# A change to a kernel

A Trainium2 kernel in Tile. Each change is traced through the code before it is run; then its result is given, and at the end why.

## The inputs

From the reference program:

~~~python
D_MODEL = 2048
BATCH = 1
SEQ = 256
DEPTH = 1
LRU_WIDTH = D_MODEL
LRU_HEADS = 16
LRU_HEAD_DIM = LRU_WIDTH // LRU_HEADS
CONV_W = 4
LRU_C = 8.0
HEAD_DIM = 128
N_Q_HEADS = 16
N_KV_HEADS = 4
GQA_GROUP = N_Q_HEADS // N_KV_HEADS
WINDOW = 128
ATTN_WIDTH = N_Q_HEADS * HEAD_DIM
KV_WIDTH = N_KV_HEADS * HEAD_DIM
N_BRANCHES = 2
C_IN = 2 * LRU_WIDTH + ATTN_WIDTH + 2 * KV_WIDTH + N_BRANCHES * D_MODEL
SPLITS = tuple(np.cumsum([LRU_WIDTH, LRU_WIDTH, ATTN_WIDTH, KV_WIDTH, KV_WIDTH]).tolist())
FFN_HIDDEN = int(math.ceil(8 * D_MODEL / 3 / 256) * 256)
N_MOD = 6
EPS = 1e-6
kernel_name = "hybrid_rglru_swa_sink_adaln_block"
_drawn_inputs = setup_inputs
def setup_inputs(seed: int = 0) -> dict:
    key = jax.random.key(seed)
    ks = jax.random.split(key, 24)
    f32 = jnp.float32
    def nrm(k, shape, scale):
        return jax.random.normal(k, shape, f32) * scale
    a0 = jax.random.uniform(ks[11], (DEPTH, LRU_WIDTH), f32, 0.9, 0.999)
    p0 = a0 ** (1.0 / LRU_C)
    lru_lambda = jnp.log(p0) - jnp.log1p(-p0)
    return {
        "x": nrm(ks[0], (BATCH, SEQ, D_MODEL), 1.0),
        "c": nrm(ks[1], (BATCH, D_MODEL), 1.0),
        "ada_w": nrm(ks[2], (DEPTH, D_MODEL, N_MOD * D_MODEL), D_MODEL ** -0.5),
        "ada_b": nrm(ks[3], (DEPTH, N_MOD * D_MODEL), 0.01),
        "norm1_g": 1.0 + nrm(ks[4], (DEPTH, D_MODEL), 0.02),
        "w_in": nrm(ks[5], (DEPTH, D_MODEL, C_IN), D_MODEL ** -0.5),
        "b_in": nrm(ks[6], (DEPTH, C_IN), 0.01),
        "conv_w": nrm(ks[7], (DEPTH, CONV_W, LRU_WIDTH), CONV_W ** -0.5),
        "conv_b": nrm(ks[8], (DEPTH, LRU_WIDTH), 0.01),
        "lru_wa": nrm(ks[9], (DEPTH, LRU_HEADS, LRU_HEAD_DIM, LRU_HEAD_DIM), LRU_HEAD_DIM ** -0.5),
        "lru_ba": nrm(ks[10], (DEPTH, LRU_WIDTH), 0.01),
        "lru_wx": nrm(ks[12], (DEPTH, LRU_HEADS, LRU_HEAD_DIM, LRU_HEAD_DIM), LRU_HEAD_DIM ** -0.5),
        "lru_bx": nrm(ks[13], (DEPTH, LRU_WIDTH), 0.01),
        "lru_lambda": lru_lambda,
        "sinks": nrm(ks[14], (DEPTH, N_Q_HEADS), 0.5),
        "w_lru_out": nrm(ks[15], (DEPTH, LRU_WIDTH, D_MODEL), LRU_WIDTH ** -0.5),
        "w_attn_out": nrm(ks[16], (DEPTH, ATTN_WIDTH, D_MODEL), ATTN_WIDTH ** -0.5),
        "w_o": nrm(ks[17], (DEPTH, D_MODEL, D_MODEL), D_MODEL ** -0.5),
        "norm2_g": 1.0 + nrm(ks[18], (DEPTH, D_MODEL), 0.02),
        "w_ffn_in": nrm(ks[19], (DEPTH, D_MODEL, 2 * FFN_HIDDEN), D_MODEL ** -0.5),
        "w_ffn_out": nrm(ks[20], (DEPTH, FFN_HIDDEN, D_MODEL), FFN_HIDDEN ** -0.5),
        "final_g": 1.0 + nrm(ks[21], (D_MODEL,), 0.02),
    }
def setup_inputs(seed=0):
    import zlib
    import numpy as np
    out = dict(_drawn_inputs(seed))
    spreads = {}
    factors = {'ada_b': 2.782,
     'norm1_g': 4.259,
     'b_in': 4.816,
     'conv_b': 5.821,
     'lru_ba': 40.35,
     'lru_bx': 27.97,
     'sinks': 7.97,
     'norm2_g': 4.583,
     'final_g': 7.701}
    for name, (base, spread) in spreads.items():
        noise = np.random.default_rng([zlib.crc32(name.encode()), seed]).standard_normal(out[name].shape)
        drawn = base * np.exp(spread * noise) if base else spread * noise
        out[name] = __import__('jax').numpy.asarray(drawn.astype(out[name].dtype))
    for name, factor in factors.items():
        out[name] = (out[name] * factor).astype(out[name].dtype)
    return out
~~~

## The kernel

This version passes the check below. Parts that the changes do not touch are left out, as marked.

~~~python
import math
from contextlib import ExitStack
import concourse.bass as bass
import concourse.tile as tile
from concourse import mybir
from concourse.masks import make_identity
from concourse._compat import with_exitstack
F32 = mybir.dt.float32
F32R = mybir.dt.float32r
AF = mybir.ActivationFunctionType
ALU = mybir.AluOpType
AX = mybir.AxisListType
PSUM = bass.MemoryType.PSUM
P = 128
D = 2048
S = 256
NK = D // P
# ... lines 18 to 22 left out
CH = 1024
# ... lines 24 to 26 left out
V_CB = V_CW + 64
V_BA, V_BX, V_LAM = V_CB + 16, V_CB + 32, V_CB + 48
V_ADA = V_CB + 64
V_SINK = V_ADA + 96
# ... lines 31 to 38 stand in the diff
N_PIECES, N_F, K_FIRST = 3, 4, 2
H_0 = 2.0
H_US = 0.07
AHEAD_T = 2.5
SLACK = (2.0, 2.0, 3.0)
# ... lines 44 to 47 left out
SEVEN = tuple(range(6, 36, 4))
SEVEN_1, SLAB_7 = (4, 6, 10, 12), 1
SLAB_G = 4
# ... lines 51 to 57 stand in the diff
    ctx: ExitStack, tc, vecs, x_t, x_r, ada_k, ada_t, w_in, bv_row, bm_row, lru_w, w_lru, w_att, w_o,
    w_f1, w_f2a, w_f2d, w_f2b, w_f2c, fg_row, out,
):
    nc = tc.nc
# ... lines 62 to 71 stand in the diff
        used["b4"] -= b4
        used["m"] -= m
    def b4(name, dt=F32, shape=(4, S)):
        used["b4"] += 1
        return bp.tile([P, *shape], dt, tag="b4", name=name)
    def h_tiles(name):
        ts = [bp.tile([P, 2, 2, S], F32R, tag="b4", name=f"{name}{i}") for i in range(N_H)]
        return [[ts[kt // 2][:, kt % 2, i, :] for i in range(2)] for kt in range(NK)]
    def sum_bank(name):
        return ps.tile([P, 512], F32, tag="bank", name=name)
    def wtile(name):
        return ps.tile([P, 2, S], F32, tag="bank", name=name)
    def mtile(name):
        used["m"] += 1
# ... lines 86 to 88 left out
    def rows(t):
        return slice(t * P, (t + 1) * P)
    def early_root():
        nc.scalar.activation(sp.tile([P, 1], F32, tag="st", name="early"), eps_t, AF.Sqrt)
    vec = const.tile([P, NV], F32, name="vec")
    nc.sync.dma_start(vec, vecs)
    def load_x(name):
        ts = []
        for q in range(4):
            t = b4(f"{name}{q}")
            nc.sync.dma_start(t, x_t[:, 4 * q:4 * q + 4, :])
            ts.append(t)
# ... lines 101 to 111 left out
    def keep_warm(n, of_w=False):
        warm = in_rows_of(wtile("warm")) if of_w else mtile("warm")
        for _ in range(n):
            nc.tensor.matmul(warm[:, 0:P], lhsT=ones, rhs=ones, start=True, stop=True)
        free(m=0 if of_w else 1)
    keep_warm(N_WARM[0])
# ... lines 118 to 126 stand in the diff
            crow_of(i).rearrange("p (j n) -> p j n", n=P), ident.unsqueeze(1).broadcast_to([P, 4, P]),
            cact[:, 4 * i:4 * i + 4].unsqueeze(2).broadcast_to([P, 4, P]), op=ALU.mult,
        )
        c_ps.append(mtile(f"c_ps{i}"))
# ... lines 131 to 140 left out
    def c_rows(a, b):
        for i in range(a, b):
            nc.vector.tensor_copy(crow_of(i), c_ps[i])
            free(m=1)
# ... lines 145 to 159 left out
    clock = {"pe": 0.0, "dve": 0.0, "act": 0.0, "dma": 0.0, "slack": SLACK[0]}
    def charge(dve=0.0, act=0.0):
        clock["dve"] = max(clock["dve"], clock["pe"]) + dve
        clock["act"] = max(clock["act"], clock["pe"]) + act
    def load_time(cols):
        clock["dma"] = max(clock["dma"], clock["pe"]) + cols * T_DMA
        return clock["dma"] + 2
    posts = []
    streams = []
    sides = []
    def run_posts():
        for g in list(posts):
            try:
                charge(*next(g))
            except StopIteration:
                posts.remove(g)
    class Side:
        def __init__(self, gen, most=1):
            self.gen, self.most = gen, most
            self.cost = next(gen)
        def fits(self):
            c = self.cost
            return all(n == 0 or used[k] + n <= room[k] for k, n in zip(("b4", "m"), c[2:4])) and (len(c) < 5 or c[4]())
        def advance(self, force=False):
            if self.cost is None or not (force or self.fits()):
                return False
            charge(*self.cost[:2])
            self.cost = next(self.gen, None)
            return True
        def finish_to(self, there):
            while not there():
                assert self.advance(True)
        def finish(self, meanwhile):
            while self.cost is not None:
                if not self.advance():
                    clock["pe"] += 1
                    meanwhile()
# ... lines 197 to 208 left out
        def __init__(self, src, cols, mm, post=None, keep=False, weight=1, used=None, before=()):
# ... lines 210 to 212 left out
    items = []
    live = {}
    at = {"fill": 0, "add": 0, "load": 0, "made": 0, "hi": 0, "lo": 0}
# ... lines 216 to 221 left out
    def do_load(i):
        src, cols = items[i].src, items[i].cols
# ... lines 224 to 226 left out
        raw = wp.tile([P, CH], F32, tag="raw", name=f"raw{i}", bufs=AHEAD - 1)
        cs = items[i].used
        nc.sync.dma_start(raw[:, cs], src)
        live[i] = [raw, None, None, load_time(cs.stop - cs.start)]
# ... lines 231 to 246 left out
        live[i][1], live[i][3] = hi, clock["act"]
# ... lines 248 to 253 left out
        raw, hi = live[i][0], live[i][1]
# ... lines 255 to 257 left out
        live[i][2], live[i][3] = lo, clock["dve"]
# ... lines 259 to 262 left out
    def step(i):
        it = items[i]
        if not items[min(i + N_LO, len(items)) - 1].keep:
            run_posts()
        upto("load", do_load, i + AHEAD)
        upto("made", do_made, i + N_MADE)
        upto("hi", do_hi, i + N_HI)
        upto("lo", do_lo, i + N_LO)
        if items[min(i + N_LO, len(items)) - 1].keep:
# ... lines 272 to 276 left out
        for h in streams:
            h.fetch()
        _, hi, lo, t = live.pop(i)
        clock["pe"] = max(clock["pe"], t)
        end = clock["pe"] + it.cols * T_PE * it.weight
        it.mm(hi, lo)
        run_sides(end)
        clock["pe"] = end
        if it.post is not None:
            posts.append(it.post())
# ... lines 287 to 290 left out
        nc.tensor.matmul(ps, lhsT=lh, rhs=rh, start=start, stop=False, skip_group_check=True)
        nc.tensor.matmul(ps, lhsT=lh, rhs=rl, start=False, stop=False, skip_group_check=True)
        nc.tensor.matmul(ps, lhsT=ll, rhs=rh, start=False, stop=stop, skip_group_check=True)
    def add_slab(slab, name, act, k0, k1, post, in_rows=False, before=None, late=0):
        banks = []
        def products(a, b):
            def go(hi, lo):
                if a == k0 + late and before is not None:
                    before()
                if a == k0:
                    banks.extend(wtile(f"{name}_{k0}_{i}") for i in range(2))
# ... lines 302 to 304 left out
                for kt, f in parts:
# ... lines 306 to 308 left out
                    if in_rows:
                        w = (hi[:, c0:c0 + 512], lo[:, c0:c0 + 512])
                        mm3(banks[f].rearrange("p j n -> p (j n)"), (ah[:, rows(f)], al[:, rows(f)]), w, first, last)
# ... lines 312 to 315 left out
        for a in range(k0, k1, 2):
            b = min(a + 2, k1)
            items.append(Item(
# ... lines 319 to 321 left out
    def seven(loads, block, by_k, act, bank, begin, end, post=None):
        got = {}
        where = {(k, n): (k, n * 512) if by_k else (n, k * 512) for k in range(2) for n in range(2)}
        def products(*jobs):
            def go(hi, lo):
                for a, c0, to in jobs:
                    shared = to in "pqru"
                    w = [h[:, c0:c0 + 512] for h in (hi, lo)]
# ... lines 330 to 336 stand in the diff
            for j in range(2):
                nc.gpsimd.dma_start(got["x"][:, j * 512:(j + 1) * 512], block(j, j), accum_op=ALU.add)
        def first(i):
            return got["x"], 0
        def second(i):
# ... lines 342 to 348 stand in the diff
        plain = ((0, (0, 0), "p"), (1, (1, 0), "00"), (6, (1, 1), "01"))
        for l in range(2):
            jobs = [(a, where[kn][1], to) for a, kn, to in plain if where[kn][0] == l]
            cs = [where[kn][1] for _, kn, _ in plain if where[kn][0] == l]
            used = (min(cs), max(cs) + 512)
            items.append(Item(
                loads[l][:, slice(*used)], CH, products(*jobs), weight=0.25 * len(jobs), used=used,
            ))
        items.append(Item(first, CH, products((3, 0, "r"), (5, 512, "u")), weight=0.5))
        items[-1].sums = fill, add
        items.append(Item(second, CH, products((4, 0, "q"), (2, 512, "10")), post, weight=0.5))
    def sums_of(to, a11, a12, a21, a22):
        s1, s2, s3, s4 = (to[:, i, :] for i in range(SUMS))
        nc.vector.tensor_tensor(s1, a21, a22, op=ALU.subtract)
        nc.vector.tensor_tensor(s3, a11, a21, op=ALU.subtract)
# ... lines 364 to 424 stand in the diff
    def x_norm(kt, n):
        x = xT[kt // 4][:, kt % 4:kt % 4 + n, :]
        nc.vector.tensor_tensor(x, x, rx.unsqueeze(1).broadcast_to([P, n, S]), op=ALU.mult)
        normed.update(range(kt, kt + n))
    hx = {}
    def h_f32(kt):
        tj = hx[kt] = sp.tile([P, S], F32, tag="t2", name=f"hx{kt}")
        nc.scalar.activation(
            tj, xT[kt // 4][:, kt % 4, :], AF.Identity, bias=modc[:, 0, kt:kt + 1], scale=modc[:, 1, kt:kt + 1],
# ... lines 434 to 437 left out
    def modulated():
        for kt in range(2):
# ... lines 440 to 448 left out
        for kt in range(2, NK):
# ... lines 450 to 458 left out
        free(b4=4)
# ... lines 460 to 463 left out
    def start_post(i, s, last):
        def post(banks):
# ... lines 466 to 474 left out
            if i == 0 and s == SL_V:
                free(b4=1)
            if not last:
                return
            if s != SL_V:
                for j in range(4):
                    for t in range(2):
                        nc.tensor.transpose(banks[j // 2][:, j % 2, rows(t)], a[:, t, j * P:(j + 1) * P], ident)
                for j in range(4):
                    v = V_BIN + 4 * s + j
                    nc.scalar.activation(acc[s][:, j, :], banks[j // 2][:, j % 2, :], AF.Identity, bias=vec[:, v:v + 1])
                yield 0, 1.7
            ready.add(s)
        return post
    def piece_ready(i):
# ... lines 490 to 496 stand in the diff
    def load_bias():
        bvb.append(b4("bvb", F32, (512,)))
        nc.sync.dma_start(bvb[0], bv_row.partition_broadcast(P))
    class First:
# ... lines 501 to 508 left out
        def products(self, kt, n):
            if kt == 0:
                self.banks.append([
                    wtile(f"w{n}_{i}") if n < 2 else mtile(f"w{n}_{i}").rearrange("p (j n) -> p j n", n=S)
                    for i in range(2)
                ])
            for t in range(2):
                nc.tensor.matmul(
                    in_rows_of(self.banks[n][t]), lhsT=hx[kt][:, rows(t)], rhs=self.w[kt, n],
                    start=kt == 0, stop=kt == K_FIRST - 1, skip_group_check=True,
                )
            if n % 2:
                free(b4=1)
        def post(self, n):
            for _ in start_post(0, self.slabs[n], False)(self.banks[n]):
                pass
            if n > 1:
                free(m=2)
    def cuts():
        ends, t = [[0] * len(START)], 0.0
        for i in range(N_PIECES):
            row = []
            for n, k0 in enumerate(ends[-1]):
                k1 = K_FIRST if i == 0 and n < N_F else k0 + 1
                while not (i == 0 and n < N_F) and k1 < NK and k1 + 1 <= H_0 + H_US * (t + (k1 - k0) * T_PE * 512):
# ... lines 534 to 536 left out
                row.append(k1)
            ends.append(row)
# ... lines 539 to 547 left out
            )
    gate_d = {m: dp.tile([NK, P], F32, name=f"gate_d{m}") for m in (2, 5)}
    def ada_to(*ms):
# ... lines 551 to 557 stand in the diff
        nc.tensor.transpose(ps[0:NK, 0:P], modc[:, m, :], ident)
        row = sp.tile([P, S], F32, tag="t2", name=f"g{m}_row")
        nc.scalar.copy(row[0:NK, 0:P], ps[0:NK, 0:P])
        free(m=1)
# ... lines 562 to 566 left out
    def decay(_):
        lam = vec[:, V_LAM:V_LAM + NK]
# ... lines 569 to 575 left out
        nc.scalar.activation(z_, z_, AF.Exp, scale=-1.0)
# ... lines 577 to 592 left out
        nc.vector.tensor_scalar(psp, psp, 8.0, None, op0=ALU.mult)
        ready.add("decay")
    y_hi, y_lo = {}, {}
# ... lines 596 to 602 stand in the diff
            yield 1.3, 0
            h = 4 * g + j
            cw = lambda k: vec[:, V_CW + 16 * k + h:V_CW + 16 * k + h + 1]
            nc.vector.tensor_scalar(
                uc[:, j, :], u[:, j, :], cw(3), vec[:, V_CB + h:V_CB + h + 1], op0=ALU.mult, op1=ALU.add
            )
            for k in range(3):
                d = 3 - k
                nc.vector.scalar_tensor_tensor(
                    uc[:, j, d:], u[:, j, :S - d], cw(k), uc[:, j, d:], op0=ALU.mult, op1=ALU.add
                )
        waiting = []
        def sigmoids():
            for ps, dst, i, vb in waiting:
                for j in range(2):
                    h = 4 * g + 2 * i + j
                    nc.scalar.activation(dst[:, 2 * i + j, :], ps[:, j, :], AF.Sigmoid, bias=vec[:, vb + h:vb + h + 1])
            waiting.clear()
            free(m=2)
        for i in range(2):
# ... lines 623 to 625 left out
            for w, dst, vb in ((0, r, V_BA), (1, ig, V_BX)):
                ps = mtile(f"lr{g}{w}{i}").rearrange("p (j n) -> p j n", n=S)
                for j in range(2):
                    nc.tensor.matmul(
                        ps[:, j, :], lhsT=lw[:, w, 2 * i + j, :], rhs=uc[:, 2 * i + j, :],
                        start=j == 0, stop=True, skip_group_check=True,
                    )
                waiting.append((ps, dst, i, vb))
        free(b4=1)
# ... lines 635 to 639 left out
        for j in range(4):
# ... lines 641 to 643 left out
            nc.scalar.activation(a[:, j, :], r[:, j, :], AF.Exp, scale=nsp[:, h:h + 1])
            nc.scalar.activation(r[:, j, :], r[:, j, :], AF.Tanh, scale=psp[:, h:h + 1])
# ... lines 646 to 659 left out
        free(b4=5)
# ... lines 661 to 666 left out
        free(b4=1)
# ... lines 668 to 681 left out
    at_hi, at_lo = {}, {}
    def attention(g):
# ... lines 684 to 688 left out
        for blk in range(2):
# ... lines 690 to 723 left out
            for j in range(4):
                nc.scalar.activation(sc[:, j, :], sc[:, j, :], AF.Exp, bias=nm[:, j:j + 1], accum_out=den[:, j:j + 1])
# ... lines 726 to 732 left out
            for kb in range(blk + 1):
# ... lines 734 to 736 left out
                pts.append(pt)
            yield 0, 0.55 * (blk + 1)
            for kb in range(blk + 1):
                pT = sp.tile([P, 512], F32, tag="t2", name=f"pT{g}{blk}{kb}")
                nc.scalar.copy(pT, pts[kb])
                pTs.append(pT)
            free(m=blk + 1)
# ... lines 744 to 748 left out
            dst = slice(blk * P, (blk + 1) * P)
            yield 0, 0.55
            nc.scalar.copy(oh[:, :, dst], pov)
            yield 0.6, 0
            nc.vector.tensor_tensor(ol[:, :, dst], pov, f32(oh[:, :, dst]), op=ALU.subtract)
            free(m=1)
        free(b4=2)
        at_hi[g], at_lo[g] = oh, ol
    def mixers(todo):
        for f, g in todo:
# ... lines 759 to 761 left out
    def load_gate_bias(s):
        def before():
            bias[s] = sp.tile([P, 512], F32, tag="bm", name=f"bm{s}", bufs=1)
            nc.sync.dma_start(bias[s], bm_row[(s - SL_GL) * 512:(s - SL_GL + 1) * 512].partition_broadcast(P))
        return before
    def gate_post(s, i, to):
        def post(banks):
            dst, b = b4(f"gate{s}", F32, (2, 512)), bias.pop(s)
            for t in range(2):
                nc.vector.tensor_tensor(dst[:, t, :], in_rows_of(banks[t]), b, op=ALU.add)
            yield 1.4, 0
            nc.scalar.activation(dst, dst, AF.Sigmoid)
            to[i] = dst
# ... lines 775 to 778 left out
            nc.vector.tensor_tensor(g[:, t, :], in_rows_of(banks[t]), g[:, t, :], op=ALU.mult)
    def lru_post(s):
        def post(banks):
# ... lines 782 to 790 stand in the diff
    def turned(rows_, name):
        pts = [mtile(f"{name}{i}").rearrange("p (j n) -> p j n", n=S) for i in range(2)]
        for j in range(4):
            for t in range(2):
                nc.tensor.transpose(pts[j // 2][:, j % 2, rows(t)], rows_[:, t, j * P:(j + 1) * P], ident)
        return pts
    def parts_of(pts, hi, lo):
# ... lines 798 to 802 left out
        free(m=2)
        yield 1.4, 0
    def att_post(s):
        def post(banks):
# ... lines 807 to 816 left out
            free(b4=2)
# ... lines 818 to 820 left out
    def of(his, los, until=None):
        def act(kt):
            g = kt // 4
            while until is not None and g not in los:
                assert until(g), (used, [x.cost for x in mix])
            while until is None and g not in los:
# ... lines 827 to 832 left out
    aact = of(at_hi, at_lo, lambda g: force(g))
# ... lines 834 to 838 left out
    def first_gate():
        gate_rows(2)
        for h in range(2):
            g1.append(b4(f"g1{h}", F32, (CH,)))
# ... lines 843 to 845 left out
    x1d = dp.tile([S, D], F32, name="x1d")
    xr, x1T, pts = [], {}, {}
    ss2 = const.tile([P, 2, 4], F32, name="ss2")
    def load_rows(s):
        def before():
# ... lines 851 to 857 stand in the diff
    def g1_of(s):
        return g1[s // 2][:, s % 2 * 512:(s % 2 + 1) * 512]
    def o_post(s):
        def post(banks):
# ... lines 862 to 872 left out
            for t in range(2):
                nc.scalar.activation(y[:, t, :], xr[s][:, t, :], AF.Square, accum_out=ss2[:, t, s:s + 1])
            keep_rows(s)
            free(b4=1)
# ... lines 877 to 881 left out
    def hold_sides():
        clock["slack"] = -1e9
        return 0, 0
    items[-2].before.append(hold_sides)
    def turn(p, of_w=False):
        pt = wtile(f"pt{p}") if of_w else mtile(f"pt{p}").rearrange("p (j n) -> p j n", n=S)
        for j in range(2):
            for t in range(2):
                c = (2 * p + j) % 4 * P
                nc.tensor.transpose(pt[:, j, rows(t)], xr[p // 2][:, t, c:c + P], ident)
        pts[p] = (pt, 0 if of_w else 1)
    def turned_copy(p, eng):
        pt, m = pts.pop(p)
        x1T[p] = b4(f"x1T{p}", F32, (2, S))
        eng(x1T[p], pt)
        free(m=m)
    h2, h_sum = {}, {}
    def second_norm(banks):
        sides[:] = [ada]
        clock["slack"] = SLACK[1]
        hh = h2["parts"] = h_tiles("h2_")
# ... lines 903 to 905 left out
        for t in range(2):
            nc.vector.tensor_tensor(y[:, t, :], in_rows_of(banks[t]), g1_of(3), op=ALU.mult)
            nc.vector.tensor_tensor(xr[3][:, t, :], xr[3][:, t, :], y[:, t, :], op=ALU.add)
            nc.scalar.activation(y[:, t, :], xr[3][:, t, :], AF.Square, accum_out=ss2[:, t, 3:4])
# ... lines 910 to 916 left out
        nc.scalar.activation(sr, sr, AF.Sqrt, bias=eps_t, scale=1.0 / D)
# ... lines 918 to 920 left out
        r2, diag = b4("r2")[:, 0, :], y[:, 0, 0:S]
        nc.vector.tensor_scalar(diag[:, rows(0)], ident, sr[:, 0:1], None, op0=ALU.mult)
# ... lines 923 to 937 left out
        def high(p):
            for j in range(2):
                kt = 2 * p + j
                nc.scalar.activation(hh[kt][0], x1T[p][:, j, :], AF.Identity, bias=modc[:, 3, kt:kt + 1])
        def low(p):
            for j in range(2):
                kt = 2 * p + j
                nc.vector.scalar_tensor_tensor(
                    hh[kt][1], x1T[p][:, j, :], modc[:, 3, kt:kt + 1], f32(hh[kt][0]),
                    op0=ALU.add, op1=ALU.subtract,
                )
        def rest():
# ... lines 950 to 957 left out
            for k in SEVEN_1:
                x = x1T[k // 2]
                for j in range(2):
                    nc.scalar.activation(x[:, j, :], x[:, j, :], AF.Identity, bias=modc[:, 3, k + j:k + j + 1])
                yield 0, 1.0
                hs = sp.tile([P, 512], F32, tag="t2", name=f"hs{k}").rearrange("p (i n) -> p i n", n=P)
                sums_of(hs, x[:, 0, rows(0)], x[:, 1, rows(0)], x[:, 0, rows(1)], x[:, 1, rows(1)])
# ... lines 965 to 980 left out
        posts.append(rest())
    f_hi, f_lo, f_sum, silu = {}, {}, {}, {}
    def h2act(kt):
        return h2["parts"][kt]
# ... lines 985 to 991 left out
    def up_f_post(s):
        def post(banks):
            sg = silu.pop(s)
# ... lines 995 to 998 left out
            pts = turned(sg, f"ft{s}_")
            yield 0, 0
            yield from f_parts(s, pts)
        return post
    def f_parts(s, pts):
        seven_ = [j for j in range(2) if 4 * s + 2 * j in SEVEN]
        if not seven_:
            fh, fl = b4(f"fh{s}", F32R), b4(f"fl{s}", F32R)
            yield from parts_of(pts, fh, fl)
            f_hi[s], f_lo[s] = fh, fl
            return
        plain_ = [j for j in range(2) if j not in seven_]
        if plain_:
            fc = b4(f"fc{s}", F32R, (2, 2, S))
            nc.scalar.copy(fc[:, 0], pts[plain_[0]])
        for j in seven_:
            fs = f_sum[4 * s + 2 * j] = b4(f"fs{s}{j}", F32, (8, P))
            nc.scalar.copy(fs[:, 0:2, :], pts[j][:, :, 0:P])
            nc.scalar.copy(fs[:, 2, :], pts[j][:, 1, P:])
        yield 0, 1.3
        if plain_:
            nc.vector.tensor_tensor(fc[:, 1], pts[plain_[0]], f32(fc[:, 0]), op=ALU.subtract)
            f_hi[s], f_lo[s] = fc[:, 0], fc[:, 1]
        for j in seven_:
            fs = f_sum[4 * s + 2 * j]
            sums_of(fs[:, 3:7, :], fs[:, 0, :], fs[:, 1, :], pts[j][:, 0, P:], fs[:, 2, :])
        free(m=2)
        yield 1.5, 0
    def add_pair(s):
        banks, v = {}, {}
        def bank(to):
            if to not in banks:
                banks[to] = sum_bank(f"f{to}_{s}")
            return banks[to]
        def plain(k, n):
            def go(hi, lo):
                for t in range(2):
                    for kt in (k, k + 1):
                        c0 = (kt - k) * 512
                        a = [h[:, rows(t)] for h in h2act(kt)]
                        mm3(bank(f"{t}{n}"), a, (hi[:, c0:c0 + 512], lo[:, c0:c0 + 512]), kt == 0, kt == NK - 1)
            return go
        def act(k):
            def of_a(a):
                if a > 2:
                    return [h_sum[k][:, h, a - 3, :] for h in range(2)]
                return [h[:, rows(a // 2)] for h in h2act(k + (a > 0))]
            return of_a
        def shared():
            for i in range(2):
                v[i] = b4(f"v{i}_{s}", F32, (2, 512))
            g, x = v[0], v[1]
            nc.scalar.copy(g[:, 0, :], banks["p"])
            yield 0, 0.6
            nc.vector.tensor_tensor(x[:, 0, :], banks["q"], g[:, 0, :], op=ALU.add)
            nc.vector.tensor_tensor(g[:, 1, :], banks["u"], x[:, 0, :], op=ALU.add)
            yield 1.3, 0
# ... lines 1056 to 1058 left out
        def gated_rows():
# ... lines 1060 to 1066 left out
            free(b4=1)
            yield 4.0, 1.4
            yield 0, 0
            pts = turned(x, f"ft{s}_")
            free(b4=1)
            yield 0, 0
            yield from f_parts(s, pts)
        start = len(items)
# ... lines 1075 to 1078 left out
        for k in [next(kinds[c]) for c in turns]:
# ... lines 1080 to 1087 left out
            for n in range(2):
                items.append(Item(loads[n], CH, plain(k, n), gated_rows if (k, n) == (others[-1], 1) else None))
        if s == SLAB_G:
            items[start + 2].before.append(all_modulations)
# ... lines 1092 to 1104 left out
    def x2_of(t, a, b):
        return fin["x2", t, a // CH][:, a % CH:(b - 1) % CH + 1]
    def g2_of(a, b):
        return fin["g2", a // CH][:, a % CH:(b - 1) % CH + 1]
    def fg_of(a, b):
        return fin["fg", a // CH][:, a % CH:(b - 1) % CH + 1]
# ... lines 1111 to 1114 left out
    def fetch(h, *what):
        def stage():
            cs = slice(h * CH, (h + 1) * CH)
            for t in what:
                if t == "fg":
                    x = fin["fg", h] = bp.tile([P, CH], F32, tag="b4", name=f"fg{h}")
                    nc.sync.dma_start(x, fg_row[cs].partition_broadcast(P))
                elif t == "g2":
                    x = fin["g2", h] = bp.tile([P, CH], F32, tag="b4", name=f"g2{h}")
                    nc.sync.dma_start(x, gate_half(5, h))
                else:
                    x = fin["x2", t, h] = bp.tile([P, CH], F32, tag="b4", name=f"x2{t}{h}")
                    nc.sync.dma_start(x, x1d[rows(t), cs])
            return 0, 0
        return stage
# ... lines 1130 to 1148 left out
    def seven_last(k, n, src):
# ... lines 1150 to 1158 left out
        def own(to):
# ... lines 1160 to 1193 left out
        free(b4=2)
# ... lines 1195 to 1197 left out
    def add_block(t, ps, c0, cols, dst=None):
# ... lines 1199 to 1201 left out
        dst = x2 if dst is None else dst
        nc.vector.tensor_tensor(dst, y, x2, op=ALU.add)
# ... lines 1204 to 1207 left out
        nc.scalar.activation(y, x2, AF.Square, accum_out=fin["ss"][:, t, n:n + 1])
# ... lines 1209 to 1246 left out
    for i, k in enumerate(range(EARLY, NH, 2)):
        items.append(Item(
            w_f2b[i], CH, out_products([(k, 2, 0), (k + 1, 2, 512)]), blocks(2, 3) if k == NH - 2 else None,
        ))
    held = []
    def root(t, ss, bias):
        r = sp.tile([P, 1], F32, tag="r3", name=f"r3{t}")
        nc.scalar.activation(r, ss, AF.Sqrt, bias=bias, scale=1.0 / D)
        return r
    def finish_first():
        for _ in residual(0, 3):
# ... lines 1258 to 1262 left out
        o, late = out[rows(0), :], x2_of(0, 1536, D)
        nc.scalar.activation(fin["x2", 0, 0], fin["x2", 0, 0], AF.Copy, scale=r)
        nc.sync.dma_start(o[:, :CH], fin["x2", 0, 0])
        nc.vector.scalar_tensor_tensor(late, late, r, fg_of(1536, D), op0=ALU.mult, op1=ALU.mult)
        nc.vector.tensor_scalar(x2_of(0, CH, 1536), x2_of(0, CH, 1536), r, None, op0=ALU.mult)
        nc.sync.dma_start(o[:, CH:], fin["x2", 0, 1])
# ... lines 1269 to 1272 left out
    def last_rows():
        for i in range(2):
            ps = fin["late", i] = wtile(f"late{i}")[:, 0, :]
            for n, (hi, lo, (kt, _, c0)) in enumerate(held):
                mm3(
                    ps, [a[:, rows(1)] for a in fact(kt)], [w[:, c0 + i * 256:c0 + (i + 1) * 256] for w in (hi, lo)],
                    n == 0, n == len(held) - 1,
                )
    def finish_last():
        ss = fin["ss"][:, 1, :]
        a, b = 1536, 1792
        y, _ = add_block(1, fin["late", 0], a, 256)
        nc.scalar.activation(y, x2_of(1, a, b), AF.Square, accum_out=ss[:, 3:4])
        z = b4("z")[:, 0, :]
        y, _ = add_block(1, fin["late", 1], b, 256, z)
        nc.scalar.activation(y, z, AF.Square, accum_out=ss[:, 4:5])
        pre = sp.tile([P, 1], F32, tag="st", name="st31")
        nc.vector.tensor_reduce(pre, ss[:, 0:4], axis=AX.X, op=ALU.add)
        nc.vector.tensor_scalar(pre, pre, 1.0 / D, EPS, op0=ALU.mult, op1=ALU.add)
        nc.vector.tensor_tensor(x2_of(1, a, b), x2_of(1, a, b), fg_of(a, b), op=ALU.mult)
        nc.vector.tensor_tensor(x2_of(1, b, D), z, fg_of(b, D), op=ALU.mult)
        r = root(1, ss[:, 4:5], pre)
        nc.vector.reciprocal(r, r)
        for i in (0, 2, 3, 1):
            cs = slice(i * 512, (i + 1) * 512)
            x2 = x2_of(1, cs.start, cs.stop)
            if i == 0:
                nc.scalar.activation(x2, x2, AF.Copy, scale=r)
            else:
                nc.vector.tensor_scalar(x2, x2, r, None, op0=ALU.mult)
            if i == 3:
                nc.sync.dma_start(out[rows(1), CH:], fin["x2", 1, 1])
            elif i < 2:
                nc.scalar.dma_start(out[rows(1), cs], x2)
    for i, k in enumerate(range(EARLY, NH, 2)):
        items.append(Item(
            w_f2c[i], CH,
            out_products([(k, 3, 0), (k + 1, 3, 512)], (0,), held, last_rows if k == NH - 2 else None), keep=True, weight=0.5,
        ))
    todo = iter([(decay, 0)] + [(f, g) for f in (lru, attention) for g in range(4)])
# ... lines 1313 to 1329 stand in the diff
    for t in range(2):
        for q in (2, 3):
            nc.tensor.matmul(
                ssc[:, t:t + 1], lhsT=sqx[q][:, 0, rows(t)], rhs=ones[:, 0:1], start=q == 2, stop=q == 3,
# ... lines 1334 to 1336 left out
    nc.scalar.activation(rc, ssc[:, 0:2], AF.Sqrt, bias=eps_t, scale=1.0 / D)
    free(m=1)
    sum_first(NK // 2, NK)
    def until(cols):
        while not cols <= cols_done:
            ada.advance(True)
    ada.advance(True)
    ada.advance(True)
    nc.vector.reciprocal(rc, rc)
    diag = sqx[0][:, 2, :]
    nc.vector.tensor_scalar(diag[:, rows(0)], ident, rc[:, 0:1], None, op0=ALU.mult)
    nc.scalar.activation(diag[:, rows(1)], ident, AF.Copy, scale=rc[:, 1:2])
    rx_ps = mtile("rx_ps")[:, 0:S]
    nc.tensor.matmul(rx_ps, lhsT=ones, rhs=diag, start=True, stop=True)
    keep_warm(N_WARM[2])
    rx = sp.tile([P, S], F32, tag="rx", name="rx", bufs=1)
    nc.scalar.copy(rx, rx_ps)
    dst = modc[:, 1, 0:1]
    nc.vector.tensor_tensor_reduce(
        out=sqx[0][:, 1, 0:P], in0=sc_ps, in1=ident, op0=ALU.mult, op1=ALU.add, scale=1.0,
        scalar=vec[:, V_ADA + NK:V_ADA + NK + 1], accum_out=dst,
    )
    nc.vector.scalar_tensor_tensor(dst, dst, 1.0, vec[:, V_N1:V_N1 + 1], op0=ALU.add, op1=ALU.mult)
# ... lines 1360 to 1362 left out
    nc.vector.scalar_tensor_tensor(x0, x0, dst, rx_ps, op0=ALU.mult, op1=ALU.mult)
    hx[0] = sp.tile([P, S], F32, tag="t2", name="hx0")
    nc.vector.tensor_scalar(hx[0], x0, modc[:, 0, 0:1], None, op0=ALU.add)
    normed.update((0, 1))
    free(b4=6, m=1)
    for n in range(N_F):
        begin.products(0, n)
    for _ in range(3):
        hmod.advance(True)
# ... lines 1372 to 1378 stand in the diff
    hmod.finish_to(lambda: 1 in h_done)
    upto("hi", do_hi, 1)
    upto("lo", do_lo, 1)
    hmod.advance(True)
    for n in range(2):
# ... lines 1384 to 1390 stand in the diff
    upto("hi", do_hi, 3)
# ... lines 1392 to 1400 stand in the diff
    run_posts()
    assert not posts
    finish_first()
    finish_last()
def _layout(i):
# ... lines 1406 to 1408 left out
    def slabs(w):
        n = w.shape[1] // 512
        return w.reshape(NK, P, n, 512).transpose(2, 1, 0, 3).reshape(n, P, NK * 512)
    def pairs(w):
        return w.reshape(-1, 2, P, 512).transpose(0, 2, 1, 3).reshape(-1, P, CH)
# ... lines 1414 to 1421 left out
    a_t = np.stack([ada_w[:, m * D:(m + 1) * D].T.reshape(NK, P, D) for m in ADA_T])
    lru = np.stack([f("lru_wa")[0], f("lru_wx")[0]]).reshape(2, 4, 4, P, P).transpose(1, 3, 0, 2, 4)
    w2 = f("w_ffn_out")[0]
    a_k = ada_w[:, D:D + P].reshape(2, NK // 2, P, P).transpose(0, 2, 1, 3)
    made = {
        "vecs": vecs, "x_t": f("x")[0].T.reshape(NK, P, S).transpose(1, 0, 2), "x_r": f("x")[0], "ada_k": a_k,
        "ada_t": a_t,
        "w_in": slabs(f("w_in")[0]), "bv_row": f("b_in")[0, 6656:7168], "bm_row": f("b_in")[0, 7168:], "lru_w": lru,
        "w_lru": slabs(f("w_lru_out")[0]), "w_att": slabs(f("w_attn_out")[0]), "w_o": slabs(f("w_o")[0]),
        "w_f1": slabs(f("w_ffn_in")[0]), "w_f2a": w2[:, :CH].reshape(NH, P, CH),
        "w_f2d": w2[:EARLY * P, CH:].reshape(EARLY, P, CH),
        "w_f2b": pairs(w2[EARLY * P:, CH:CH + 512]), "w_f2c": pairs(w2[EARLY * P:, CH + 512:]),
        "fg_row": f("final_g"),
    }
    return {k: np.ascontiguousarray(v) for k, v in made.items()}
def kernel(**inputs):
# ... lines 1438 to 1441 left out
    for name, a in _layout(inputs).items():
        arrays[f"in_{name}_dram"] = a
        args.append(
            nc.dram_tensor(f"in_{name}_dram", a.shape, mybir.dt.from_np(a.dtype), kind="ExternalInput").ap()
        )
    args.append(nc.dram_tensor("out_dram", (S, D), F32, kind="ExternalOutput").ap())
# ... lines 1448 to 1450 left out
    return r.results[0]["out_dram"].reshape(1, S, D)
~~~

## The check

Each version is built for the chip and then run in the instruction-level simulator with its race detector on. The run must end, and the outputs must be finite and agree with the reference within bounds. A version can fail by a data race, a semaphore race, a deadlock, NaN or inf, wrong values, a read of memory that it has not written, or a refusal by the build. The simulator fills memory that was never written with NaN and refuses most reads of bytes that still belong to an earlier tile. Tile gives a tile its slot at its first write; tiles of one tag take their slots in the order in which the code first writes them, while other ready work may be reordered; a deadlock over slots is found when the kernel is built.

## Change 1, to the kernel above

~~~diff
--- before.py
+++ after.py
@@ -31,8 +31,8 @@
 NV = V_SINK + 16
 SL_U, SL_LG, SL_Q, SL_K, SL_V, SL_GL, SL_GA = 0, 4, 8, 12, 13, 14, 18
 ADA_T = (0, 1, 2, 3, 4, 5)
-AHEAD, N_HI, N_LO, N_ADA, N_B4 = 6, 4, 3, 2, 25
-N_H, N_C = 8, 2
+AHEAD, N_HI, N_LO, N_ADA, N_B4 = 6, 4, 3, 2, 21
+N_H, N_EARLY = 8, 1
 N_K = 1
 N_WARM = (6, 15, 5)
 N_WARM_2 = (2, 5)
@@ -51,7 +51,6 @@
 TURNS_1 = {1: "---7-77-"}
 TURNS = "--7-7-7-7-7-7-7-7-"
 EARLY = NH - 2 * N_HOLD
-N_SPARE = 5
 T_PE, T_DVE, T_ACT, T_DMA = 2.62 / 1024, 1.13 / 1024, 0.95 / 1024, 1.46 / 1024
 @with_exitstack
 def hybrid_layer(
@@ -62,10 +61,24 @@
     ctx.enter_context(tc.manual_schedule())
     const = ctx.enter_context(tc.tile_pool(name="const", bufs=1))
     wp = ctx.enter_context(tc.tile_pool(name="wp", bufs=1))
-    bp = ctx.enter_context(tc.tile_pool(name="bp", bufs=N_B4 + N_H + N_ADA + N_C))
+    bp = ctx.enter_context(tc.tile_pool(name="bp", bufs=N_B4 + N_H))
     sp = ctx.enter_context(tc.tile_pool(name="sp", bufs=2))
     ps = ctx.enter_context(tc.tile_pool(name="ps", bufs=8, space=PSUM))
     dp = ctx.enter_context(tc.tile_pool(name="dp", bufs=1, space=bass.MemoryType.DRAM))
+    pools = {}
+    def open_pool(kind, bufs):
+        guard = tc.tile_pool(name=kind, bufs=bufs, side="right", reuse_waits="tile")
+        pools[kind] = ctx.enter_context(ExitStack()), None
+        stack = pools[kind][0]
+        pools[kind] = stack, stack.enter_context(guard)
+    def close_pool(kind):
+        pools.pop(kind)[0].close()
+    def wide(kind, name):
+        return pools[kind][1].tile([P, D], F32, tag="b8", name=name)
+    def late(name):
+        return pools["late"][1].tile([P, CH], F32, tag="b4", name=name)
+    open_pool("rows", N_ADA + 1)
+    open_pool("early", N_EARLY)
     used = {"b4": 0, "m": 0}
     room = {"b4": N_B4 - 1, "m": 4}
     def free(b4=0, m=0):
@@ -118,9 +131,9 @@
     cact = const.tile([P, NK], F32, name="cact")
     nc.scalar.activation(cact, vec[:, V_C:V_C + NK], AF.Silu)
     early_root()
-    crow = [bp.tile([P, CH], F32, tag="b4", name=f"crow{j}") for j in range(N_C)]
+    crow = wide("rows", "crow")
     def crow_of(i):
-        return crow[i // 2][:, i % 2 * 512:(i % 2 + 1) * 512]
+        return crow[:, i * 512:(i + 1) * 512]
     c_ps = []
     for i in range(4):
         nc.vector.tensor_tensor(
@@ -330,7 +343,7 @@
                     mm3(bank(to), act(a), w, begin and shared, end and shared)
             return go
         def fill():
-            x = got["x"] = bp.tile([P, CH], F32, tag="b4", name="wx")
+            x = got["x"] = late("wx")
             for j in range(2):
                 nc.gpsimd.dma_start(x[:, j * 512:(j + 1) * 512], block(0, 1))
         def add():
@@ -342,7 +355,7 @@
             def raw(*kn):
                 l, c0 = where[kn]
                 return live[i - 3 + l][0][:, c0:c0 + 512]
-            y = bp.tile([P, CH], F32, tag="b4", name="wy")
+            y = late("wy")
             nc.vector.tensor_tensor(y[:, 0:512], got["x"][:, 0:512], raw(1, 1), op=ALU.add)
             nc.vector.tensor_tensor(y[:, 512:], y[:, 0:512], raw(1, 0), op=ALU.add)
             return y, 1.3
@@ -364,61 +377,57 @@
         nc.vector.tensor_tensor(s2, s1, a11, op=ALU.subtract)
         nc.vector.tensor_tensor(s4, a12, s2, op=ALU.add)
     modc = const.tile([P, 6, NK], F32, name="modc")
-    class Halves:
+    class Rows:
         def __init__(self, srcs):
-            self.srcs, self.got, self.n, self.own = srcs, [], 0, 0
-            self.spare, self.limit, self.ahead = lambda: False, len(srcs), AHEAD_T
+            self.srcs, self.got, self.n = srcs, [], 0
+            self.most = {"rows": N_ADA, "early": N_EARLY}
+            self.limit, self.ahead = len(srcs), AHEAD_T
         def fetch(self):
-            while self.n < min(len(self.srcs), self.limit) and clock["dma"] < clock["pe"] + self.ahead:
-                if self.own < N_ADA:
-                    t = bp.tile([P, CH], F32, tag="b4", name=f"aw{self.n}")
-                    self.own += 1
-                    kind = "own"
-                elif self.spare():
-                    t = b4(f"aw{self.n}", F32, (CH,))
-                    kind = "b4"
-                else:
+            while self.n < self.limit and clock["dma"] < clock["pe"] + self.ahead:
+                kind = next((k for k, n in self.most.items() if n > 0), None)
+                if kind is None:
                     return
+                self.most[kind] -= 1
+                t = wide(kind, f"aw{self.n}")
                 nc.sync.dma_start(t, self.srcs[self.n])
                 self.n += 1
-                self.got.append((t, kind, load_time(CH)))
+                self.got.append((t, kind, load_time(D)))
         def here(self):
             return bool(self.got) and self.got[0][2] < clock["pe"] + LATE
         def take(self):
             t, kind, _ = self.got.pop(0)
-            if kind == "own":
-                self.own -= 1
-            else:
-                free(b4=1)
+            if kind in self.most:
+                self.most[kind] += 1
             return t
     cols_done = set()
-    def ada_cols(todo, halves):
+    def ada_cols(todo, wrows):
         yield 0, 0
         for group in todo:
-            for j in range(2):
-                for m, kt in group:
-                    v = V_ADA + m * NK + kt
-                    dst = modc[:, m, kt:kt + 1]
-                    if not halves.got:
-                        halves.fetch()
-                    yield CH * T_DVE + 0.1, 0, 0, 0, halves.here
-                    r = halves.take()
-                    nc.vector.tensor_tensor_reduce(
-                        out=r, in0=r, in1=crow[j], op0=ALU.mult, op1=ALU.add, scale=1.0,
-                        scalar=dst if j else vec[:, v:v + 1], accum_out=dst,
-                    )
-                    halves.fetch()
             for m, kt in group:
+                v = V_ADA + m * NK + kt
+                dst = modc[:, m, kt:kt + 1]
+                if not wrows.got:
+                    wrows.fetch()
+                yield D * T_DVE + 0.1, 0, 0, 0, wrows.here
+                r = wrows.take()
+                nc.vector.tensor_tensor_reduce(
+                    out=r, in0=r, in1=crow, op0=ALU.mult, op1=ALU.add, scale=1.0,
+                    scalar=vec[:, v:v + 1], accum_out=dst,
+                )
+                wrows.fetch()
                 if m in (1, 4):
                     g, dst = (V_N1 if m == 1 else V_N2) + kt, modc[:, m, kt:kt + 1]
                     nc.vector.scalar_tensor_tensor(dst, dst, 1.0, vec[:, g:g + 1], op0=ALU.add, op1=ALU.mult)
                 cols_done.add((m, kt))
+        close_pool("lw")
+        close_pool("rows")
+        open_pool("late", 2 * (N_ADA + 1 + N_EARLY))
     h = h_tiles("h")
     def hact(kt):
         while kt not in h_done:
             if not hmod.advance() and not ada.advance():
                 clock["pe"] += 1
-                halves.fetch()
+                wrows.fetch()
         return h[kt]
     normed = set()
     h_done = set()
@@ -490,7 +499,10 @@
         def before():
             if i == N_PIECES - 1:
                 sides[:0] = mix
-                halves.spare = lambda: False
+                del wrows.most["early"]
+                room["b4"] += 2 * N_EARLY
+                close_pool("early")
+                open_pool("lw", 2 * N_EARLY)
                 clock["slack"] = SLACK[2]
         return before
     bvb = []
@@ -551,7 +563,7 @@
         while not {(m, kt) for m in ms for kt in range(NK)} <= cols_done:
             if not ada.advance():
                 clock["pe"] += 1
-                halves.fetch()
+                wrows.fetch()
     def gate_rows(m):
         ada_to(m)
         ps = mtile(f"g{m}_ps")
@@ -596,7 +608,8 @@
     def lru(g):
         yield 0, 0, 4, 0, lambda: {SL_U + g, SL_LG + g, "decay"} <= ready
         u, gate = acc[SL_U + g], acc[SL_LG + g]
-        lw = b4(f"lw{g}", F32, (2, 4, P))
+        used["b4"] += 1
+        lw = pools["lw"][1].tile([P, 2, 4, P], F32, tag="b4", name=f"lw{g}")
         uc, r, ig = b4(f"uc{g}"), b4(f"r{g}"), b4(f"ig{g}")
         nc.sync.dma_start(lw, lru_w[g])
         for j in range(4):
@@ -782,9 +795,6 @@
             clock["slack"] = SLACK[1]
             if s == 3:
                 free(b4=8)
-                halves.spare = lambda: len(halves.got) - halves.own < N_SPARE and not h2 and (
-                    len(at_lo) == 4 or used["b4"] + 4 <= room["b4"]
-                )
             gated(banks, gl[s])
             yield 1.4, 0
         return post
@@ -851,7 +861,7 @@
             xr.append(b4(f"xr{s}", F32, (2, 512)))
             nc.sync.dma_start(xr[s], x_r[:, s * 512:(s + 1) * 512].rearrange("(t p) n -> p t n", p=P))
             if s == 3:
-                ada_to(3, 4)
+                ada_to(3, 4, 5)
         return before
     def keep_rows(s):
         nc.sync.dma_start(x1d[:, s * 512:(s + 1) * 512].rearrange("(t p) n -> p t n", p=P), xr[s])
@@ -1313,17 +1323,15 @@
     mix = [Side(mixers(todo)) for _ in range(2)]
     cols = [[(m, kt) for m in (1, 0) if m == 0 or kt >= N_K] for kt in range(NK)]
     cols += [[(m, kt), (m, kt + 1)] for m in (2, 4, 3, 5) for kt in range(0, NK, 2)]
-    halves = Halves([
-        ada_t[ADA_T.index(m), kt, :, j * CH:(j + 1) * CH] for group in cols for j in range(2) for m, kt in group
-    ])
-    ada = Side(ada_cols(cols, halves), 3)
+    wrows = Rows([ada_t[ADA_T.index(m), kt] for group in cols for m, kt in group])
+    ada = Side(ada_cols(cols, wrows), 3)
     hmod = Side(modulated(), 2)
     def fetch_to(n):
-        halves.spare, halves.limit, halves.ahead = lambda: halves.n < n, n, 1e9
-        halves.fetch()
-    fetch_to(2)
+        wrows.limit, wrows.ahead = n, 1e9
+        wrows.fetch()
+    fetch_to(1)
     begin.load(0)
-    fetch_to(6)
+    fetch_to(3)
     begin.load(1)
     sum_first(0, NK // 2)
     ssc = mtile("ssc")
@@ -1372,7 +1380,7 @@
     upto("load", do_load, 2)
     until({(0, 1), (1, 1)})
     hmod.advance(True)
-    fetch_to(10)
+    fetch_to(5)
     for n in range(N_F):
         begin.products(1, n)
     upto("load", do_load, AHEAD - 1)
@@ -1384,7 +1392,7 @@
         begin.post(n)
     upto("hi", do_hi, 2)
     until({(0, 2), (1, 2)})
-    fetch_to(14)
+    fetch_to(7)
     begin.post(2)
     hmod.finish_to(lambda: 2 in h_done)
     upto("lo", do_lo, 2)
@@ -1392,9 +1400,8 @@
     upto("lo", do_lo, 3)
     begin.post(3)
     clock.update(pe=T_START[0], dve=T_START[1], act=T_START[1])
-    halves.spare = lambda: len(halves.got) - halves.own < N_SPARE
-    halves.limit, halves.ahead = len(halves.srcs), AHEAD_T
-    streams.append(halves)
+    wrows.limit, wrows.ahead = len(wrows.srcs), AHEAD_T
+    streams.append(wrows)
     sides.extend((hmod, ada))
     for i in range(len(items)):
         step(i)
~~~

### Trace

1. Hunks in order.
- Constants: `N_B4` 25 to 21; `N_C` and `N_SPARE` go; `N_EARLY = 1`.
- Pools: `bp` gets `N_B4 + N_H` slots; right-side pools `rows` (3 slots of `[P, D]`) and `early` (1 slot) are opened.
- `crow`: one wide tile instead of two halves.
- `seven`: `wx` and `wy` move from `bp` to `late`.
- `Halves` becomes `Rows`; one `tensor_tensor_reduce` runs over D per column; at its end `ada_cols` closes `lw` and `rows` and opens `late`.
- `piece_ready`: closes `early`, opens `lw` (2 slots), raises `room`.
- `lru`: `lw` comes from its own pool. `o` posts lose `spare`. `load_rows(3)` forces m=5 too. The `fetch_to` numbers are halved.

2. Space. Old `bp`: 25+8+2+2 = 37 slots of 4 KiB, 151552 bytes. New `bp`: 21+8 = 29 slots, 118784 bytes. `rows` is 3 x 8192 = 24576 and `early` is 8192, so the sum is 151552 again. `lw` is 2 x 4096, as large as `early`. `late` is 2*(2+1+1) = 8 slots, 32768 bytes, as large as `rows` plus `early`. The byte total does not grow, so the build is not refused for space here.

3. `crow`: `crow_of(i)` is `crow[:, i*512:(i+1)*512]`, i=0..3, covering 2048 columns. Formerly tile i//2 at i%2*512 held the same values. The reduction's `in1=crow` has shape [P, 2048], and `ada_t[m, kt]` is [P, D]. Both inputs are SBUF tiles starting at partition 0. The seed is `vec[:, v:v+1]`, once, where the old code seeded j=0 with it and j=1 with `dst`. Values agree up to summation order.

4. Does the fetch order match the take order? The list is `for group in cols for m, kt in group`, and the generator walks `todo` by group and then m, kt. Each take pops the front. Prologue limits 1, 3, 5, 7 are half of 2, 6, 10, 14. With two `rows` slots and one `early`, `fetch_to(1)` and `fetch_to(3)` together get aw0, aw1, aw2. `crow` is the third `rows` tile, so no slot is over-claimed. `fetch_to(5)` stops at `kind is None` if nothing was taken, and `ada_cols` fetches again later. It closes.

5. Can an `early` tile be unread when that pool closes? `del wrows.most["early"]` leaves an entry in `got`, and `take` skips the count because of `if kind in self.most`. Its reader may follow the close. The next owner of those bytes is `lw`, first written in `lru(0)`, which waits for `{SL_U + g, SL_LG + g, "decay"} <= ready`. The last start piece must be multiplied first, and `ada` is a side with up to three advances. Queue order is FIFO over at most three entries, so the read is normally issued before. How the builder treats a read after a pool closes is not printed, so no finding rests on it.

6. Pool nesting. `early` sits above `rows` and goes first; `lw` takes its place; then `lw`, `rows` close in that order, and `late` opens. Is `late` open before `wx`? `load_rows(3)` calls `ada_to(3, 4, 5)`, and the other columns come earlier in `cols`, so the generator ends in that advance. All `lru` outputs were consumed by the w_lru slabs before the output projection. The first `seven` belongs to FFN slab 1, a whole FFN slab after that. It closes. 96 columns at about 2.36 us each make an end before the last `lru` unlikely.

7. Now the slots of `bp`. What moved out of it: ada halves, `crow`, `lw`, `wx`, `wy`. In the FFN phase only `wx` and `wy` moved. Every other FFN tile that came from `bp` still comes from it, by `b4(...)` or `bp.tile(... tag="b4")`, while `bp` fell from 37 to 29. The 8 slots of `late` can serve only `late(name)`, whose two callers are `wx` and `wy`.

8. FFN tiles. FFN_HIDDEN = ceil(5461.33/256)*256 = 5632, so 44 row tiles, 11 slabs. `f_parts` leaves two 4 KiB tiles per slab: `fh`, `fl`, or `fc` plus one `fs` for slabs 1..8 (SEVEN = 6, 10, ..., 34 puts one pair in each). Each is read only by the down projection, which contracts over all 44 and starts its column sums with PSUM banks that the up projection also needs. So they accumulate. First trip, slab 0: 2 live. Middle, slab 5 finished: 12. Slab 9 finished: 20.

9. Other tiles. `h_tiles("h2_")` takes 8 slots, live into slab 10, since every `plain(k, n)` reads `h2act(kt)`. In slab 10 `shared()` makes `v0_10` and `v1_10`, [P, 2, 512], one slot each, when the shared sums end; the printed turn string `"---7-77-"` has a plain pair after the last 7. If all 8 `h2` tiles were still live then, 20 + 8 + 2 = 30 slots would be wanted and 29 exist. `h_sum[k][:, h, a - 3, :]` also needs 2 x 4 x 128 x 4 = 4096 bytes for each of 4 k; their allocation is left out, but from `bp` they would make 34. The old pool covered that count with 37.

10. Is there a guard? `room["b4"]` is only consulted by `Side.fits`. FFN posts run by `run_posts`, and `b4` merely increments `used`. `free` alters counters only; a slot frees when its tile's last use is done. No check defers `v1_10`.

11. What does the excess do? `v0_10` and `v1_10` must be written to empty banks p, q, u and let slab 10 go on to `gated_rows`. The first slot to return is one of h2, whose last readers are products of slab 10. Under the manual order the ACT/DVE write waits for those. For a write blocked in an earlier slab, those products need the later weight pieces, made by ACT and DVE instructions queued behind the blocked write. With `h_sum` and earlier slabs counted, the shortage starts around slab 8 or 9, where h2 is needed for all later slabs, and f tiles until the down projection. The waits form a cycle.

12. The down projection repeats it: 22 f tiles, plus `x2`, `g2`, `fg` at four per half, is 26 for one half and 30 for both. Some f tiles may be dead by the second half, so this is secondary.

13. Weighing. Values, operands, fetch order and bytes hold up. The tail of the `early` pool is a lesser risk. The slot shortage in `bp` depends on static counts and comes on every schedule. The forecast is that the build finds tiles waiting for slots that only later instructions can release, a deadlock. The left-out allocation of `h_sum` and order of the last slab are the remaining doubt.

Verdict before the run: it deadlocks (chance of passing: 23 in 100).

### Result

The version deadlocked.

~~~text
DeadlockException: Deadlock detected!
Tile v1_8_10206 (needed by I-10226, InstTensorTensor from kernel.py::1063) is waiting for a slot of tag 'b4' of pool 'bp' (bufs=29); all of that tag's slots are held by fc1_7645, fc2_8027, fc3_8414, fc4_8796, fc5_9178, fc6_9560, fc7_9942, fh0_7268, fl0_7269, fs11_7647, fs21_8029, fs31_8416, fs41_8798, fs51_9180, fs61_9562, fs71_9944, h2_0_6733, h2_1_6734, h2_2_6735, h2_3_6736, h2_4_6737, h2_5_6738, h2_6_6739, h2_7_6740, hs10_7266, hs12_7353, hs4_7081, hs6_7165, v0_8_10205.
Tile raw490_10329 (needed by I-10330, InstDMACopy from kernel.py::242) is waiting for a slot of tag 'raw' of pool 'wp' (bufs=5); all of that tag's slots are held by raw483_10179, raw484_10193, raw485_10208, raw486_10228, raw487_10255.
Tile f10_9_10270 (needed by I-10271, InstMatmult from kernel.py::304) is waiting for a slot of tag 'bank' of pool 'ps' (bufs=8); all of that tag's slots are held by f00_8_9881, f00_9_10263, f01_8_9902, f10_8_9888, f11_8_9909, fq_8_10019, fr_8_10002, fu_8_10006.
If the tiles on a line above must be live at the same time, raise bufs= for their tag or give some of them another tag.
  line 1455, in kernel: with tile.TileContext(nc) as tc:
~~~

## Trying a fix

Steps 7 to 11 found it: `bufs=29` of `bp` are held by 16 f tiles, 8 `h2` tiles, 4 `hs` tiles and `v0_8`, so `v1_8` is the thirtieth. The `raw490` and `f10_9` lines are its followers. A repair must let long-lived FFN tiles use the idle slots of `late`.

~~~diff
--- before.py
+++ after.py
@@ -1023,5 +1023,10 @@
             nc.scalar.copy(fc[:, 0], pts[plain_[0]])
         for j in seven_:
-            fs = f_sum[4 * s + 2 * j] = b4(f"fs{s}{j}", F32, (8, P))
+            if s < 5:
+                used["b4"] += 1
+                fs = late(f"fs{s}{j}").rearrange("p (i n) -> p i n", n=P)
+            else:
+                fs = b4(f"fs{s}{j}", F32, (8, P))
+            f_sum[4 * s + 2 * j] = fs
             nc.scalar.copy(fs[:, 0:2, :], pts[j][:, :, 0:P])
             nc.scalar.copy(fs[:, 2, :], pts[j][:, 1, P:])
~~~

The `fs` tiles of slabs 1 to 4 move to `late`, of equal size. Slab 9 then wants 18 + 8 + 4 + 2 - 4 = 28 of 29 slots, and slab 10 can reuse the `hs` slots. The down projection leaves 11 slots beside 18 f tiles. `late` keeps four slots for `wx` and `wy`, likely enough. Space does not grow. The main risks are the left-out lookahead of `fill`, the late fetches, and a race that the deadlock hid. Chance of passing: 66 in 100.

The patched version passed the check.

The run confirms that four `fs` tiles in `late` end the shortage; the patched version was not run on a chip. The patch cures the fault. It gives up four of the eight slots that `wx` and `wy` had, so their loads have less room to run ahead. The sentence "A repair must let long-lived FFN tiles use the idle slots of `late`" is too strict: the message also names a larger `bufs=`, and whether the space allows one was not tried. The forecast's reuse of the `hs` slots in slab 10 and its eleven slots for the down projection rest partly on left-out lines; passing proves no exact peak.

## Why change 1 failed

The rule is that a tile gets its slot at its first write, and it is stated with the check. A slot comes back only after the tile's last use, and a pool's free slots serve only tiles allocated from that pool. `free` and `used` change neither.

Before the change these lines were protected by one pool of 37 slots: the ones that the `ada` halves and `crow` had left could take any FFN tile.

On a chip. The build stops while the instructions are being ordered, so no program exists and nothing reaches a chip.

The trace in hindsight. The forecast was right. Steps 7 to 11 decided it. Step 9 counted slab 10; step 11 moved the shortage to "around slab 8 or 9", and it came at slab 8, where 30 slots were wanted.

Step 1 is false in "`o` posts lose `spare`": that hunk stands in `lru_post`, not in `o_post`. Step 6 is false in "96 columns": `cols` starts m = 1 at `N_K` = 1, so 15 + 16 + 64 = 95. Step 7 is likely false in "only `wx` and `wy` moved": before the change `load_rows(3)` forced only m = 3 and 4, so `ada` halves of m = 5 could still take slots of `bp` in the first FFN slabs. Step 9 is likely false in giving slab 10 the string `"---7-77-"`: `TURNS_1` holds it under the key 1, which is likely slab 1, since the line that looks it up is left out.

The `h_sum` allocation was left out; the `hs` names in `bp` settle that doubt. Steps 6 and 8 lean on unprinted item order. Step 12's further shortage did not show: the patched version ran the down projection with four f tiles in `late`. It also keeps step 5's early close of the pool.

To carry over. When a change splits slots off a shared pool into a side pool, count the live tiles that still use the old tag in every phase, and check which tiles can really use the slots that were split off.
